# A change to a kernel

A Trainium2 kernel in Tile. Each change is traced through the code before it is run; then its result is given, and at the end why.

## The inputs

From the reference program:

~~~python
D_MODEL = 2048
BATCH = 1
SEQ = 256
DEPTH = 1
N_HEADS = 16
HEAD_DIM = D_MODEL // N_HEADS
N_KV_GROUPS = 4
GROUP_SIZE = N_HEADS // N_KV_GROUPS
Q_DIM = N_HEADS * HEAD_DIM
KV_DIM = N_KV_GROUPS * HEAD_DIM
CMP_LEN = 32
CMP_STRIDE = 16
SEL_BLOCK = 64
SEL_TOPN = 16
WINDOW = 512
Q_BLOCK = 64
SSM_CH = D_MODEL
SSM_GROUP = 16
SSM_NGROUPS = SSM_CH // SSM_GROUP
SSM_STATE = 64
DT_MIN = 1e-3
DT_MAX = 1e-1
D_FF = 4 * D_MODEL
EPS = 1e-6
NEG = -1e30
BIG = 1e6
PROJ_WIDTHS = [Q_DIM, KV_DIM, KV_DIM, KV_DIM, KV_DIM, KV_DIM, KV_DIM,
               3 * N_HEADS, SSM_CH, 2 * D_MODEL]
PROJ_COLS = sum(PROJ_WIDTHS)
PROJ_SPLITS = [int(v) for v in np.cumsum(PROJ_WIDTHS)[:-1]]
kernel_name = "hybrid_nsa_s5_gated_block"
~~~

The reference program's inputs, by name, type and shape:

~~~text
x: float32 [1, 256, 2048]
c: float32 [1, 2048]
w_ada: float32 [1, 2048, 12288]
b_ada: float32 [1, 12288]
g_mix: float32 [1, 2048]
w_in: float32 [1, 2048, 11312]
w_ck1: float32 [1, 32, 128, 128]
w_ck2: float32 [1, 128, 128]
pe_ck: float32 [1, 32, 128]
w_cv1: float32 [1, 32, 128, 128]
w_cv2: float32 [1, 128, 128]
pe_cv: float32 [1, 32, 128]
a_re: float32 [1, 128, 64]
a_im: float32 [1, 128, 64]
log_dt: float32 [1, 128]
b_re: float32 [1, 128, 64, 16]
b_im: float32 [1, 128, 64, 16]
c_re: float32 [1, 128, 16, 64]
c_im: float32 [1, 128, 16, 64]
d_skip: float32 [1, 2048]
w_glu: float32 [1, 2048, 2048]
b_glu: float32 [1, 2048]
w_out: float32 [1, 2048, 2048]
g_mlp: float32 [1, 2048]
w_up: float32 [1, 2048, 8192]
w_down: float32 [1, 8192, 2048]
g_final: float32 [2048]
~~~

## The kernel

This version passes the check below. Parts that the changes do not touch are left out, as marked.

~~~python
from contextlib import ExitStack
import numpy as np
import concourse.bass as bass
import concourse.tile as tile
from concourse import mybir
from concourse._compat import with_exitstack
FT = mybir.dt.float32
FR = mybir.dt.float32r
I32 = mybir.dt.int32
AF = mybir.ActivationFunctionType
OP = mybir.AluOpType
AX = mybir.AxisListType
D = 2048
SEQ = 256
NH = 16
HD = 128
EPS = 1e-6
MAGIC = 12582912.0
C_Q, C_KC, C_KS, C_VS, C_KW, C_VW, C_GT, C_SSM, C_GA, C_GB = (
    0, 2048, 3072, 3584, 4096, 4608, 5120, 5168, 7216, 9264)
# ... lines 21 to 27 stand in the diff
AS0, AS1 = 2, 13
FIN_GAP = 2
LD0, LD1, P10, P11, P1N, IDLE = 8, 12, 12, 8, 69, 3
# ... lines 31 to 37 stand in the diff
STK = 0
XL, XO = 1, 0
YL = 3
NORM = 1
TB0, TB1 = 4, 20
CY = (1, 2, 1)
LD2, PB, P1A = 52, 40, 38
CL0, CL1 = -30, -5
W_GB, W_GLU, W_OUT = (2, 16), (6, 10), (8, 0)
SQD = 2
YS = 6
VA, VB, VC = 2, 8, 10
KX = 20
IDLE2 = 2
KY = 0
CHUNKS = [(0, 2), (2, 4), (4, 8), (8, 12), (12, 16)]
LEAD, TAIL = 1, 3
PASS = (2, 3, 0, 1)
def constants():
    m = np.zeros((128, 464), np.float32)
    m[:, 0:128] = np.eye(128, dtype=np.float32)
    causal = np.where(np.arange(128)[None, :] <= np.arange(128)[:, None], 0.0, -1e30)
    end = np.arange(16) * 16 + 31
    ok0 = (end[None, :] <= np.arange(128)[:, None]) & (np.arange(16) < 15)[None, :]
    ok1 = (end[None, :] <= 128 + np.arange(128)[:, None]) & (np.arange(16) < 15)[None, :]
    m[:, 128:144] = np.where(ok0, 0.0, -1e30)
    m[:, 144:272] = causal
    m[:, 272:400] = causal
    m[:, 400:416] = np.where(ok1, 0.0, -1e30)
    m[:, 416:432] = ok0
    m[:, 432:448] = ok1
    m[0::32, 448] = 1.0
    m[:, 449] = 1.0
    return m
@with_exitstack
def block_kernel(ctx, tc, cst_in, x, c, w_ada, b_ada, g_mix, w_in, w_ck2, pe_ck,
                 w_cv2, pe_cv, a_re, a_im, log_dt, b_re, b_im, c_re, c_im, d_skip,
                 w_glu, b_glu, w_out, g_mlp, w_up, w_down, g_final,
                 l_ada1, l_ada2, l_ck1, l_cv1, l_gate, l_keys, l_vals, out):
    nc = tc.nc
    V, A, PE = nc.vector, nc.scalar, nc.tensor
    cp = ctx.enter_context(tc.tile_pool(name="const", bufs=1))
    rp = ctx.enter_context(tc.tile_pool(name="regions", bufs=1))
    wp = ctx.enter_context(tc.tile_pool(name="weights", bufs=1))
    sp = ctx.enter_context(tc.tile_pool(name="staging", bufs=1))
    pp_ = ctx.enter_context(tc.tile_pool(name="psum", bufs=1, space=bass.MemoryType.PSUM))
    dp = ctx.enter_context(tc.tile_pool(name="scratch", bufs=1, space=bass.MemoryType.DRAM))
    def bank(tag):
        return pp_.tile([128, 512], FT, tag=tag, name=tag)
    def pair_bank():
        return pp_.tile([128, 2, 512], FT, tag="T12", name="T12")
    def stage():
        return sp.tile([128, 512], FT, tag="st", name="st", bufs=ST)
    def big4():
        return sp.tile([128, 1024], FT, tag="s4", name="s4", bufs=2)
    def region(tag, n):
        return rp.tile([128, n], FT, tag=tag, name=tag)
    def scratch(name, shape):
        return dp.tile(shape, FT, tag=name, name=name)
    def fr(ap):
        return ap.bitcast(FR)
    def copy(out, in_, scale=1.0):
        A.activation(out=out, in_=in_, func=AF.Copy, scale=scale)
    def tt(out, a, b, op):
        V.tensor_tensor(out=out, in0=a, in1=b, op=op)
    def ts(out, a, s1, op1, s2=None, op2=None):
        if s2 is None:
            V.tensor_scalar(out=out, in0=a, scalar1=s1, scalar2=None, op0=op1)
        else:
            V.tensor_scalar(out=out, in0=a, scalar1=s1, scalar2=s2, op0=op1, op1=op2)
    def stt(out, a, s, b, op0, op1):
        V.scalar_tensor_tensor(out=out, in0=a, scalar=s, in1=b, op0=op0, op1=op1)
    def split(src, hi, lo):
        copy(hi, src)
        tt(lo, src, hi.bitcast(FT), OP.subtract)
    cst = cp.tile([128, 464], FT, name="cst")
    ident = cst[:, 0:128]
    m0 = cst[:, 128:400]
    m1c = cst[:, 400:416]
# ... lines 117 to 124 left out
    gmlp_c, bglu_c, dskip_c, gfin_c = (cols2[:, 16 * i:16 * i + 16] for i in range(4))
# ... lines 126 to 129 left out
    gt1_c, sh2_c, sc2_c, gt2_c = (ada2[:, 16 * i:16 * i + 16] for i in range(4))
    s2 = cp.tile([128, 16], FT, name="s2")
    hb = cp.tile([128, 16], FT, name="hb")
    rbc = cp.tile([128, 256], FT, name="rbc")
# ... lines 134 to 156 left out
    units = []
# ... lines 158 to 160 left out
    def defer(n, fn):
        later.setdefault(now[0] + n, []).append(fn)
# ... lines 163 to 168 left out
    class Unit:
# ... lines 170 to 176 left out
        def prep(self):
            if self.gemm:
                w = self.width
                self.hi = hi_tile()[:, :w]
                copy(self.hi, self.raw[:, :w])
# ... lines 182 to 188 left out
    def run_units(bgs):
        n = len(units)
# ... lines 191 to 197 left out
        gemms = np.cumsum([u.gemm for u in units])
# ... lines 199 to 201 left out
        for i, u in enumerate(units):
            now[0] = u.index = i
            while loaded < min(n, i + (RAW - 2 if at_least(i) else RAW)):
                units[loaded].load()
                loaded += 1
            u.prep()
# ... lines 208 to 241 left out
    def gemm_pass(src, col0, kts, ncol, k_first, k_last, xs, banks, finish, xprep=None, halves=None,
# ... lines 243 to 254 left out
        def run(u, kt0):
# ... lines 256 to 261 left out
            for j in range(ncol // 128):
                o = made["b"][j // 2][:, (j % 2) * 256:(j % 2) * 256 + 256]
                for w, k0 in held:
                    for t in range(per):
                        kt = k0 + t
                        xh, xl = w.xs if w.xprep else (xs[0][:, kt, :], xs[1][:, kt, :])
                        at = slice(t * ncol + j * 128, t * ncol + j * 128 + 128)
                        first, last = kt == kts[0], kt == kts[-1]
# ... lines 270 to 272 left out
                        PE.matmul(out=o, lhsT=w.lo[:, at], rhs=xh, start=False, stop=last, skip_group_check=True)
# ... lines 274 to 282 left out
    def wide_pass(src, col0, pairs, finish):
        made, res = {}, []
        def run(u, k0):
            if k0 == 0:
                made["b"] = [bank(t) for t in BA]
            for j in range(4):
                o = made["b"][j]
                for t in range(2):
                    xp = pairs(k0 + t)
                    at = slice(512 * t + 128 * j, 512 * t + 128 * j + 128)
# ... lines 293 to 311 left out
    def ada1_units(ci):
# ... lines 313 to 315 left out
        for vi, off in enumerate((A_SC1, A_SH1)):
            hold = {}
            for c0 in range(0, w, 256):
                for t0 in range(0, 16, 4):
                    def run(u, t0=t0, c0=c0, vi=vi, hold=hold):
# ... lines 321 to 323 left out
                        if t0 == 12 and c0 + 256 == w:
                            st = stage()
                            copy(st[:, :w], hold["ps"][:, :w])
                            defer(1, lambda: ada1_cols(ci, vi, st))
                    res.append(Unit(four_k(off + k0 * 128 + c0, t0), run, gemm=False))
        return res
    def ada1_cols(ci, vi, st):
        k0, k1 = chunks[ci]
        n = k1 - k0
        ps = bank("T0" if vi == 0 else "T3")
        for j in range(n):
            PE.matmul(out=ps[:, j:j + 1], lhsT=st[:, j * 128:j * 128 + 128], rhs=sel, start=True, stop=True)
        if vi == 0:
            tt(s1[:, k0:k1], ps[:, :n], bada_c[:, 16 + k0:16 + k1], OP.add)
            stt(s1[:, k0:k1], s1[:, k0:k1], 1.0, gmix_c[:, k0:k1], OP.add, OP.mult)
        else:
            tt(sh1[:, k0:k1], ps[:, :n], bada_c[:, k0:k1], OP.add)
            for k in range(k0, k1, 2):
                defer(NORM * (k - k0) // 2, lambda k=k: norm_to(xT, s1, sh1, uh, ul, (k, k + 1)))
    def norm_to(src, s, sh, hi, lo, kts, row=rbc):
        t = {}
        for kt in kts:
# ... lines 346 to 348 left out
            stt(t[kt], src[:, kt, :], s[:, kt:kt + 1], row, OP.mult, OP.mult)
            A.activation(out=hi[:, kt, :], in_=t[kt], func=AF.Identity, bias=sh[:, kt:kt + 1], scale=1.0)
        for kt in kts:
            stt(lo[:, kt, :], t[kt], sh[:, kt:kt + 1], hi[:, kt, :].bitcast(FT), OP.add, OP.subtract)
# ... lines 353 to 395 left out
        ps = bank("A0")
# ... lines 397 to 400 left out
    def x_chain(xs, r2):
# ... lines 402 to 415 left out
        rms_row(bank("A0"))
        ps = bank("A1")
# ... lines 418 to 424 left out
    def rstd(o, ssum, t, rooted=False):
# ... lines 426 to 428 left out
        stt(t, o, -0.5, o, OP.mult, OP.mult)
        tt(t, t, ssum, OP.mult)
        stt(o, t, 1.5, o, OP.add, OP.mult)
    def v_exp(o, src, s):
# ... lines 433 to 436 left out
        stt(r, k, -0.693359375, r, OP.mult, OP.add)
        yield
        stt(r, k, 2.12194440e-4, r, OP.mult, OP.add)
# ... lines 440 to 476 left out
    def s5_prep():
# ... lines 478 to 490 left out
        stt(r, n, -1.5703125, ait, OP.mult, OP.add)
        stt(r, n, -4.837512969970703125e-4, r, OP.mult, OP.add)
        yield
        stt(r, n, -7.54978995489188216e-8, r, OP.mult, OP.add)
# ... lines 495 to 509 left out
        stt(co, r2, -0.5, co, OP.mult, OP.add)
# ... lines 511 to 515 left out
        stt(n, q, -4.0, n, OP.mult, OP.add)
# ... lines 517 to 566 left out
        stt(q2i, lr, 2.0, li, OP.mult, OP.mult)
# ... lines 568 to 582 left out
        ps = half()
# ... lines 584 to 680 left out
    def s5_lambda():
        dm = un["dm"]
        em = tmp.rearrange("p (r q n) -> p r q n", r=2, q=64)
        for qh in range(2):
            qs = slice(32 * qh, 32 * qh + 32)
# ... lines 686 to 771 left out
    def s5_outputs():
# ... lines 773 to 780 left out
        for ct in range(16):
# ... lines 782 to 787 left out
            for j in range(4):
                b = slice(32 * j, 32 * j + 32)
                PE.matmul(out=ps[b, 0:128], lhsT=k0[b, ct * 32:ct * 32 + 32], rhs=u[b, ct, 0, :],
                          start=True, stop=False, tile_position=(32 * j, 32 * j), skip_group_check=True)
            for r_ in range(2):
                for j in range(4):
                    b = slice(32 * j, 32 * j + 32)
                    PE.matmul(out=ps[b, 1:128], lhsT=cm[1][:, r_, 4 * ct + j, :], rhs=xt[:, r_, j, 0:127],
                              start=False, stop=r_ == 1, tile_position=(0, 32 * j), skip_group_check=True)
            for r_ in range(2):
                for j in range(4):
                    b = slice(32 * j, 32 * j + 32)
# ... lines 800 to 803 left out
            stt(st, uf, dskip_c[:, ct:ct + 1], ps[:, 0:256], OP.mult, OP.add)
# ... lines 805 to 810 left out
    def vs_units():
        made = {}
        def run(u, kt):
# ... lines 814 to 816 left out
            for t in range(2):
                xh, xl = uh[:, kt, t * 128:t * 128 + 128], ul[:, kt, t * 128:t * 128 + 128]
                for s in range(2):
                    o = made["b"][2 * t + s]
                    at = slice(512 * s, 512 * s + 512)
# ... lines 822 to 829 left out
    def gate_unit():
        def run(u):
# ... lines 832 to 846 left out
            defer(1, fin)
# ... lines 848 to 855 left out
    def proj_units(col0, dst, kt0, func, scale, wide):
# ... lines 857 to 859 left out
        for g in range(4):
            def finish(b, ps, g=g):
# ... lines 862 to 867 left out
                if b % 2:
# ... lines 869 to 872 left out
                    defer(1, rest)
            res += wide_pass(w_in[0], col0 + 512 * g, pairs, finish)
        return res
    def ada2_units(vec, half, tag):
        off = (A_GT1, A_SH2, A_SC2, A_GT2)[vec] + 1024 * half
        hold = {}
        def run(u, kt):
            if kt == 0:
                hold["a"] = big4()
                ts(hold["a"], u.raw, cond[:, 0:1], OP.mult)
            else:
                stt(hold["a"], u.raw, cond[:, kt:kt + 1], hold["a"], OP.mult, OP.add)
            if kt == 15:
                defer(FIN_GAP, fin1)
        def fin1():
            ps = bank(tag)
            for i in range(2):
                PE.matmul(out=ps[32 * i:32 * i + 32, :], lhsT=ones32, rhs=hold["a"][:, 512 * i:512 * i + 512],
                          start=True, stop=True, tile_position=(0, 32 * i))
            hold["s"] = stage()
            copy(hold["s"][0:64], ps[0:64, :])
            defer(FIN_GAP, fin2)
        def fin2():
            ps = bank(tag)
            for j in range(4):
                PE.transpose(ps[:, 64 * j:64 * j + 64], hold["s"][0:64, 128 * j:128 * j + 128], ident[0:64, 0:64])
            k0 = 16 * vec + 8 * half
            bk = 32 + 16 * vec + 8 * half
            tt(ada2[:, k0:k0 + 8].rearrange("p (h j) -> p h j", h=2),
               ps[:, 0:256].rearrange("p (j h n) -> p h j n", j=4, h=2)[:, :, :, 0],
               bada_c[:, bk:bk + 8].rearrange("p (h j) -> p h j", h=2), OP.add)
            if vec == 2 and half == 1:
                stt(s2, sc2_c, 1.0, gmlp_c, OP.add, OP.mult)
        return [Unit([(lambda r: r, w_ada[0, kt * 128:(kt + 1) * 128, off:off + 1024])],
                     lambda u, k=kt: run(u, k), gemm=False) for kt in range(16)]
    rows = {}
    def row_units():
        def place():
            r = region("RB1", 4096)
            rows["g"], rows["f"] = r[:, 0:2048], r[:, 2048:4096]
            nc.gpsimd.dma_start(out=rows["g"], in_=b_ada[:, A_GT2:A_GT2 + D].to_broadcast([128, D]))
            nc.gpsimd.dma_start(out=rows["f"], in_=g_final.rearrange("(o n) -> o n", o=1).to_broadcast([128, D]))
        def half_units(half):
            off = A_GT2 + 1024 * half
            hold = {}
            def run(u, kt):
                if kt == 0:
                    if half == 0:
                        place()
                    hold["a"] = big4()
                    ts(hold["a"], u.raw, cond[:, 0:1], OP.mult)
                else:
                    stt(hold["a"], u.raw, cond[:, kt:kt + 1], hold["a"], OP.mult, OP.add)
                if kt == 15:
                    defer(FIN_GAP, lambda: fin_(0))
            def fin_(i):
                ps = bank("T3")
                PE.matmul(out=ps, lhsT=ones, rhs=hold["a"][:, 512 * i:512 * i + 512], start=True, stop=True)
                o = rows["g"][:, 1024 * half + 512 * i:1024 * half + 512 * i + 512]
                tt(o, ps, o, OP.add)
                if i == 0:
                    defer(FIN_GAP, lambda: fin_(1))
            return [Unit([(lambda r: r, w_ada[0, kt * 128:(kt + 1) * 128, off:off + 1024])],
                         lambda u, k=kt: run(u, k), gemm=False) for kt in range(16)]
        return half_units(0) + half_units(1)
    def ada2_pe_units(vec, quarter):
        hold = {}
        def run(u, j, half):
            hold[half] = u.raw
            if half == 0:
                return
            if j == 0:
                hold["s"] = big4()[:, 0:512]
            ps = bank("T3")
            for kt in range(16):
                r = hold[kt // 8].rearrange("p (k n) -> p k n", k=8)
                q = 32 * (kt % 4)
                PE.matmul(out=ps[q:q + 32, 0:128], lhsT=cond[:, kt:kt + 1].to_broadcast([128, 32]),
                          rhs=r[:, kt % 8, :], start=kt < 4, stop=kt >= 12, tile_position=(0, q))
            copy(hold["s"][:, 128 * j:128 * j + 128], ps[:, 0:128])
            if j == 3:
                defer(1, fin)
        def fin():
            ps = bank("T3")
            for j in range(4):
                PE.transpose(ps[:, 128 * j:128 * j + 128], hold["s"][:, 128 * j:128 * j + 128], ident)
            k0 = 16 * vec + 4 * quarter
# ... lines 960 to 967 stand in the diff
    at = {}
    def attn_setup():
        r = region("RX", 16384)
        at["r"] = r
        at["q"] = r[:, 0:4096].rearrange("p (h t) -> p h t", h=16)
        at["v"] = r[:, 4096:6144].rearrange("p (t s n) -> p t s n", t=2, s=2)
        at["K"] = r[:, 6144:8256].rearrange("p (g n) -> p g n", g=4)
        at["m"] = r[:, 8256:12352].rearrange("p (h t) -> p h t", h=16)
        at["free"] = r[:, 12352:16384]
        for i, n in enumerate(("tA", "tB")):
            at[n] = region(f"RB{i}", 4096).rearrange("p (h t) -> p h t", h=16)
        nc.sync.dma_start(out=at["K"][:, :, 0:16], in_=d_kc.rearrange("p (g n) -> p g n", g=4))
        vc = cp.tile([128, 512], FT, tag="k0", name="vc")
        nc.sync.dma_start(out=vc[0:32], in_=d_vc)
        at["vc"] = vc.rearrange("p (g n) -> p g n", g=4)
        for g in range(4):
            hs_ = slice(4 * g, 4 * g + 4)
            nc.sync.dma_start(out=at["q"][:, hs_, :], in_=d_q[:, hs_, :])
            for s in range(2):
                nc.sync.dma_start(
                    out=at["K"][:, g, 16:528].rearrange("p (t s n) -> p t s n", t=2, s=2)[:, :, s, :],
                    in_=d_k[:, 4 * s + g, :].rearrange("p (t n) -> p t n", t=2))
            yield
            nc.sync.dma_start(out=at["v"][:, :, :, 128 * g:128 * g + 128], in_=d_v[:, :, :, 128 * g:128 * g + 128])
            nc.sync.dma_start(out=at["tA"][:, hs_, :], in_=d_g[:, hs_, :])
            yield
            yield
    def load_tb():
        for g in range(4):
            hs_ = slice(4 * g, 4 * g + 4)
            nc.sync.dma_start(out=at["tB"][:, hs_, :], in_=d_g[:, 16 + 4 * g:20 + 4 * g, :])
            yield
    cz = {}
    czr = part[3]
    def compress_setup():
        cz["w2"] = czr[:, 0:256]
        pe = czr[0:64, 256:384]
        nc.gpsimd.dma_start(out=pe[0:32], in_=pe_ck[0])
        nc.gpsimd.dma_start(out=pe[32:64], in_=pe_cv[0])
        nc.gpsimd.dma_start(out=cz["w2"][:, 0:128], in_=w_ck2[0])
        nc.gpsimd.dma_start(out=cz["w2"][:, 128:256], in_=w_cv2[0])
        yield
        ps = bank("T0")
        PE.transpose(ps[:, 0:64], pe, ident[0:64, 0:64])
        pet = czr[:, 384:448]
        V.tensor_copy(out=pet, in_=ps[:, 0:64])
        yield
        mv = rx[:, 0:3840].rearrange("p (s v o g n) -> p s v o g n", s=2, v=2, o=16, g=4)
        tk = part[2].rearrange("p (k t) -> p k t", k=8)
        for s in range(2):
            for v in range(2):
                pb = pet[:, 32 * s + 16 * v:32 * s + 16 * v + 16]
                for g in range(4):
                    tt(mv[:, s, v, :, g, :].rearrange("p o n -> p n o"),
                       tk[:, 4 * s + g, 16 * v:16 * v + 240].rearrange("p (n l) -> p n l", l=16),
                       pb.unsqueeze(1).to_broadcast([128, 15, 16]), OP.add)
                    if g % 2:
                        yield
        cz["t"] = mv
    def compress_units():
        hold = {}
        res = []
        for l0 in range(0, 32, 8):
            for s, w in enumerate((l_ck1, l_cv1)):
                def run(u, l0=l0, s=s):
                    hold[s] = u
                    if s == 0:
                        return
                    if l0 == 0:
                        hold["ps"] = bank("T0")
                    ps = hold["ps"]
                    for l in range(l0, l0 + 8):
                        for i in range(2):
                            wl = hold[i].raw.rearrange("p (l e) -> p l e", l=8)[:, l - l0, :]
                            v, o = l // 16, l % 16
                            xs_ = cz["t"][:, i, v, o].rearrange("p g n -> p (g n)")
                            PE.matmul(out=ps[64 * i:64 * i + 60, 0:128], lhsT=xs_, rhs=wl, start=l == 0, stop=l == 31,
                                      tile_position=(0, 64 * i), skip_group_check=True)
                    if l0 == 24:
                        fin1()
                res.append(Unit([(lambda r: r, w[l0 // 8])], run, gemm=False))
        def fin1():
# ... lines 1050 to 1056 left out
            defer(1, lambda: fin2(hid, hv))
        def fin2(hid, hv):
# ... lines 1059 to 1064 left out
            defer(1, lambda: fin3(ht, hv, kc))
# ... lines 1066 to 1078 left out
    def attention():
# ... lines 1080 to 1149 left out
        def values(h):
# ... lines 1151 to 1153 left out
            hd = slice(128 * g, 128 * g + 128)
# ... lines 1155 to 1159 left out
            stt(m[:, h, :], at["tA"][:, h, :], 1.0, ps[:, 0:256], OP.add, OP.mult)
        for h in range(NH + 1):
            if h < NH:
                scores(h)
            if h:
                turn1(h - 1)
                turn2(h - 1)
            if h < NH:
                exps(h)
            yield
            if h < NH:
                weigh(h)
            if h:
                values(h - 1)
            yield
    def glu_units():
        res = []
        ry = {}
        def xs_of(kt0):
            if "h" not in ry:
                ry["h"], ry["l"] = uh, ul
                ry["n"] = 0
            while ry["n"] < min(16, kt0 + 2):
                k = ry["n"]
                split(un["ys"][:, k, :], ry["h"][:, k, :], ry["l"][:, k, :])
                ry["n"] += 1
        un["split"] = xs_of
        class View:
            def __init__(self, key):
                self.key = key
            def __getitem__(self, i):
                xs_of(i[1] + YL)
                return ry[self.key][i]
        for g in range(4):
            def finish(b, ps, g=g):
                st = stage()
                ct = g * 4 + 2 * b
                for j in range(2):
                    A.activation(out=st[:, 256 * j:256 * j + 256], in_=ps[:, 256 * j:256 * j + 256], func=AF.Tanh,
                                 scale=0.5, bias=hb[:, ct + j:ct + j + 1])
                ys = un["ys"][:, ct:ct + 2, :].rearrange("p k t -> p (k t)")
                tb = at["tB"][:, ct:ct + 2, :].rearrange("p k t -> p (k t)")
                stt(st, st, 1.0, ys, OP.add, OP.mult)
                stt(tb, tb, 1.0, st, OP.add, OP.mult)
            us = gemm_pass(w_glu[0], 512 * g, list(range(16)), 512, True, True, (View("h"), View("l")), BA[:2], finish,
                           joint=J_GLU)
            res += us
        return res
    hs = {}
    def out_units():
        def slot(i):
            if "s" not in hs:
                hs["s"] = region("RB0", 4096)
            f = hs["s"]
            return fr(f[:, 512 * i:512 * i + 256]), fr(f[:, 512 * i + 256:512 * i + 512])
        res = []
        for g in range(2):
            made = {}
            def xprep(kt, g=g, made=made):
                for k in range(kt, min(16, kt + 1 + XO)):
                    if k not in made:
                        made[k] = hi, lo = slot(k % 8)
                        m2 = at["m"][:, k, :]
                        if g == 0:
                            stt(m2, at["tB"][:, k, :], 0.5, m2, OP.mult, OP.add)
                        copy(hi, m2, scale=0.5)
                        stt(lo, m2, 0.5, hi.bitcast(FT), OP.mult, OP.subtract)
                return made[kt]
            def finish(b, ps, g=g):
                if "h" not in hs:
                    hs["r"] = region("RS", 4096)
                    hs["h"] = hs["r"].rearrange("p (k t) -> p k t", k=16)
                acc = at["free"][:, 0:512]
                ct = g * 8 + 2 * b
                for j in range(2):
                    stt(hs["h"][:, ct + j, :], ps[:, 256 * j:256 * j + 256], gt1_c[:, ct + j:ct + j + 1],
                        at["q"][:, ct + j, :], OP.mult, OP.add)
                hv = hs["h"][:, ct:ct + 2, :].rearrange("p k t -> p (k t)")
                if g == 0:
                    defer(1, lambda: sumsq(hv, acc, ct == 0))
# ... lines 1240 to 1247 stand in the diff
            nc.gpsimd.dma_start(out=at["q"], in_=d_xT)
            old()
            defer(4, sqrt_table)
        res[0].prep = first
        return res
    def sqrt_table():
        A.activation(out=small[:, 6:7], in_=one, func=AF.Sqrt)
    sums = {}
    def sumsq(h, acc, first):
        if first:
            A.activation(out=acc, in_=h, func=AF.Square)
        else:
            st = stage()
            A.activation(out=st, in_=h, func=AF.Square)
            defer(1, lambda: tt(acc, acc, st, OP.add))
    def squares(b, h, acc, sq, turn=None):
        A.activation(out=sq, in_=h, func=AF.Square)
        if b == 0:
            sums["ps"], sums["sq"] = pair_bank(), []
        ps = sums["ps"][:, 0]
        def add(t, first=False, last=False):
            for j in range(2):
                for k in range(2):
                    PE.matmul(out=ps[:, k:k + 1], lhsT=t[:, 256 * j + 128 * k:256 * j + 128 * k + 128], rhs=one,
                              start=first and j == 0 and k == 0, stop=last and j == 1, skip_group_check=True)
        if b and b <= SQD:
            tt(acc, acc, sums["sq"][b - 1], OP.add)
        if turn:
            turn()
        if b == 3:
            add(acc, first=True)
            for t in sums["sq"][SQD:]:
                add(t)
            add(sq, last=True)
            sv = small[:, 0:2]
            ts(sv, ps[:, 0:2], 1.0 / D, OP.mult, EPS, OP.add)
            rstd(small[:, 2:4], sv, small[:, 4:6])
        sums["sq"].append(sq)
    def rms_row(ps):
        for t in range(2):
            PE.matmul(out=ps[:, t * 128:t * 128 + 128], lhsT=small[:, 2 + t:3 + t].to_broadcast([128, 128]),
                      rhs=ident, start=t == 0, stop=True, skip_group_check=True)
        copy(rbc, ps[:, 0:256])
        return ps[:, 0:256]
    u2 = {}
    def u2_start(row):
# ... lines 1294 to 1304 stand in the diff
    def up_units():
        res = []
        def pairs(kt):
            return fr(u2["r"]).rearrange("p (s k t) -> p k s t", s=2, k=16)[:, kt]
        class Part:
            def __init__(self, key):
                self.key = key
            def __getitem__(self, i):
                return u2[self.key][i]
        def first(b, ps):
            if "h" not in h1:
                h1["h"] = region("RX", 16384).rearrange("p (k t) -> p k t", k=64)
            o = h1["h"][:, 2 * b:2 * b + 2, :].rearrange("p k t -> p (k t)")
            A.activation(out=o, in_=ps, func=AF.Relu)
            defer(1, lambda: A.activation(out=o, in_=o, func=AF.Square))
        res += gemm_pass(w_up[0], 0, list(range(16)), 1024, True, True, (Part("h"), Part("l")), BA, first, joint=J_UP)
        for g in range(2, 16):
            def finish(b, ps, g=g):
                if b % 2 == 0:
                    h1["st"] = stage()
                st = h1["st"][:, 256 * (b % 2):256 * (b % 2) + 256]
                copy(st, ps[:, 256:512])
                tt(st, ps[:, 0:256], st, OP.add)
                if b % 2:
                    st = h1["st"]
                    ct = g * 4 + b - 1
                    o = h1["h"][:, ct:ct + 2, :].rearrange("p k t -> p (k t)")
                    defer(1, lambda: stt(o, st, 0.0, st, OP.max, OP.mult))
            res += wide_pass(w_up[0], 512 * g, pairs, finish)
        return res
    fin = {}
    def h_tokens():
        fin["u"] = region("RU", 8192)
        fin["h"] = fin["u"][:, 0:4096].rearrange("p (t n) -> p t n", t=2)
        fin["m"] = fin["u"][:, 4096:6144]
        for i in range(8):
            t, q = i // 4, i % 4
            ps = bank(("T0", "T3")[i % 2])
            for j in range(4):
                PE.transpose(ps[:, 128 * j:128 * j + 128], hs["h"][:, 4 * q + j, 128 * t:128 * t + 128], ident)
            copy(fin["h"][:, t, 512 * q:512 * q + 512], ps)
            yield
    def down_units():
        def slot(i):
            if "r" not in fin:
                fin["r"] = region("RB0", 4096)
            f = fin["r"]
            return fr(f[:, 512 * i:512 * i + 256]), fr(f[:, 512 * i + 256:512 * i + 512])
        res = []
        for g in range(2):
            made, held, acc = {}, [], {}
            def xprep(kt, made=made):
                for k in range(kt, min(64, kt + 1 + XL)):
                    if k not in made:
                        made[k] = slot(k % 8)
                        split(h1["h"][:, k, :], *made[k])
                return made[kt]
            def finish(t, c, ps):
                h = fin["h"][:, t, 512 * c:512 * c + 512]
                cs = slice(512 * c, 512 * c + 512)
                m = fin["m"][:, 512 * (2 * t + c % 2):512 * (2 * t + c % 2) + 512]
                if c < 2:
                    if t == 0:
                        tt(m, ps, rows["g"][:, cs], OP.mult)
                    else:
                        copy(m, ps)
                    def rest():
                        if t == 1:
                            tt(m, m, rows["g"][:, cs], OP.mult)
                        tt(h, m, h, OP.add)
                    def square():
                        A.activation(out=m, in_=h, func=AF.Square, accum_out=ssq[:, 4 * t + c:4 * t + c + 1])
                    defer(4 + 2 * (2 * t + c), rest)
                    defer(6 + 2 * (2 * t + c), square)
                    defer(14 + 2 * (2 * t + c), lambda: tt(h, h, rows["f"][:, cs], OP.mult))
                    return
# ... lines 1381 to 1400 stand in the diff
                ts(s_, s_, 1.0 / D, OP.mult, EPS, OP.add)
                A.activation(out=small[:, 4 + t:5 + t], in_=s_, func=AF.Sqrt)
            def roots(t):
                rstd(*(small[:, 2 * i + t:2 * i + t + 1] for i in (1, 0, 2)), rooted=True)
            def store(t, q):
                r_ = small[:, 2 + t:3 + t]
                v = fin["h"][:, t, 512 * q:512 * q + 512]
                if q >= 2:
                    stt(v, v, r_, rows["f"][:, 512 * q:512 * q + 512], OP.mult, OP.mult)
                else:
                    A.activation(out=v, in_=v, func=AF.Copy, scale=r_)
                nc.sync.dma_start(out=out[0, t * 128:t * 128 + 128, 512 * q:512 * q + 512], in_=v)
            def run(u, kt, g=g, held=held, acc=acc, finish=finish):
                if kt == 0:
                    acc["b"] = [bank(t) for t in BA]
                held.append((u, kt))
                if kt != 63 and 64 - kt <= J_DOWN[g]:
                    return
                for t in range(2):
                    for s_ in range(2):
                        o = acc["b"][2 * t + s_]
                        at_ = slice(512 * s_, 512 * s_ + 512)
                        for w, k in held:
                            xh, xl = (x_[:, 128 * t:128 * t + 128] for x_ in w.xs)
                            PE.matmul(out=o, lhsT=xh, rhs=w.hi[:, at_], start=k == 0, stop=False)
                            PE.matmul(out=o, lhsT=xl, rhs=w.hi[:, at_], start=False, stop=False)
                            PE.matmul(out=o, lhsT=xh, rhs=w.lo[:, at_], start=False, stop=k == 63)
                        if kt == 63:
                            finish(t, 2 * g + s_, o)
                held.clear()
            for kt in range(64):
                u_ = Unit([(lambda r: r, w_down[0, kt * 128:(kt + 1) * 128, 1024 * g:1024 * g + 1024])],
                          lambda u, k=kt, run=run: run(u, k), xprep=lambda k=kt, xprep=xprep: xprep(k))
                u_.joint = J_DOWN[g] > 1 and kt == 63
                res.append(u_)
        return res
    def weave(main, extra, tail=6, head=0):
        if not extra:
            return list(main)
        res, ie = [], 0
        for i, u in enumerate(main):
            res.append(u)
            want = max(0, min(len(extra), (i + 1 - head) * len(extra) // (len(main) - tail - head)))
            res += extra[ie:want]
            ie = want
        return res
    with tc.manual_schedule():
        units += ada1_units(0)
        for ci in range(1, len(chunks)):
            units += merge(ada1_units(ci), first_pass_units(ci - 1))
        units += first_pass_units(len(chunks) - 1)
        e2 = []
        for h in range(6):
            if h in ADA_PE:
                e2 += ada2_pe_units(h // 2, 2 * (h % 2)) + ada2_pe_units(h // 2, 2 * (h % 2) + 1)
            else:
                e2 += ada2_units(h // 2, h % 2, "T12")
        marks["vs"] = len(units)
        vs = vs_units()
        units += vs[:VA] + weave(vs[VA:VB], compress_units(), 0) + vs[VB:VC]
        marks["E"] = len(units)
        dist = iter(np.cumsum([0] + ADA2))
        def some(a=[next(dist)]):
            lo_, a[0] = a[0], next(dist)
            return e2[lo_:a[0]]
        units += weave(vs[VC:] + gate_unit(), some())
        marks["ga"] = len(units)
        units += weave(proj_units(C_GA, d_g, 0, AF.Tanh, 0.5, True), some())
        marks["q"] = len(units)
        units += weave(proj_units(C_Q, d_q, 0, AF.Copy, HD ** -0.5, True), some())
        marks["gb"] = len(units)
        units += weave(proj_units(C_GB, d_g, 16, AF.Tanh, 0.5, False), some(), *W_GB)
        marks["glu"] = len(units)
        units += weave(glu_units(), some(), *W_GLU)
        marks["out"] = len(units)
        units += weave(out_units(), some(), *W_OUT)
# ... lines 1477 to 1483 stand in the diff
        def at_(name, f, nxt):
            return int(marks[name] + f * (marks[nxt] - marks[name]))
        bgs = [
            dict(name="x", gen=x_chain(xs, r2), start=0, end=6, total=6, tick=True),
            dict(name="xw", gen=keep_x(), start=marks["vs"] - KX, end=marks["vs"] - KX, total=1),
            dict(name="ld", gen=s5_loads(), start=LD0, end=LD0, total=1, tick=True),
            dict(name="ld2", gen=s5_loads2(), start=LD1, end=LD2, total=4, tick=True),
            dict(name="p1", gen=s5_prep(), start=P10, end=PB, total=P1A, tick=True),
            dict(name="p2", gen=s5_operands(), start=PB + 1, end=marks["vs"] - P11, total=P1N + 4 * sum(CY) + IDLE + IDLE2, tick=True),
            dict(name="cmp", gen=compress_setup(), start=marks["vs"] - 2, end=marks["vs"] + 3, total=12),
            dict(name="lam", gen=s5_lambda(), start=marks["vs"] + EM0, end=marks["vs"] + EM1, total=12, tick=True),
            dict(name="keep", gen=s5_keep(), start=marks["vs"] + EM1 + 1, end=marks["E"] - 2, total=4, tick=True),
            dict(name="chan", gen=s5_channels(), start=marks["vs"] + U0, end=marks["vs"] + U1, total=4, tick=True),
            dict(name="stk", gen=s5_inputs(), start=marks["vs"] + KI, end=marks["vs"] + KI, total=1),
            dict(name="in", gen=(x_ for _ in range(1) for x_ in un["E"]), start=marks["E"] + 1, end=marks["ga"] - 1, total=16),
            dict(name="scan", gen=s5_scan(), start=marks["ga"], end=at_("gb", SCAN_END, "glu"), total=128),
            dict(name="mat0", gen=s5_matrices(0), start=marks["q"] + CL0, end=marks["q"] + CL1, total=4, tick=True),
            dict(name="mat1", gen=s5_matrices(1), start=marks["gb"] + CM0, end=marks["gb"] + CM1, total=4, tick=True),
            dict(name="outs", gen=s5_outputs(), start=at_("gb", SCAN_END, "glu") + 1, end=marks["glu"] - 1, total=17),
            dict(name="load", gen=attn_setup(), start=marks["glu"] + AS0, end=marks["glu"] + AS1, total=13),
            dict(name="tb", gen=load_tb(), start=marks["glu"] + TB0, end=marks["glu"] + TB1, total=4, tick=True),
            dict(name="ht", gen=h_tokens(), start=marks["down"] + 6, end=marks["down"] + 46, total=8),
            dict(name="attn", gen=attention(), start=marks["glu"] + ATTN_WAIT, end=marks["out"] - 2, total=34),
        ]
        run_units(bgs)
_INS = ["x", "c", "w_ada", "b_ada", "g_mix", "w_in", "w_ck1", "w_ck2", "pe_ck", "w_cv1", "w_cv2", "pe_cv",
        "a_re", "a_im", "log_dt", "b_re", "b_im", "c_re", "c_im", "d_skip", "w_glu", "b_glu", "w_out",
        "g_mlp", "w_up", "w_down", "g_final"]
def layouts(inputs):
    ada, w_in = np.asarray(inputs["w_ada"])[0], np.asarray(inputs["w_in"])[0]
    def both(c0, c1):
        return np.concatenate([w_in[:, c:c + 512].reshape(16, 128, 512) for c in (c0, c1)], axis=2)
    res = {
        "l_ada1": ada[:, :4096].reshape(4, 4, 128, 16, 256).transpose(3, 0, 2, 1, 4).reshape(16, 4, 128, 1024),
        "l_ada2": ada[:, 4096:10240].reshape(2, 8, 128, 48, 128).transpose(3, 0, 2, 1, 4).reshape(48, 2, 128, 1024),
    }
    for n in ("ck1", "cv1"):
        w = np.asarray(inputs["w_" + n])[0]
        res["l_" + n] = w.reshape(4, 8, 128, 128).transpose(0, 2, 1, 3).reshape(4, 128, 1024)
    res["l_gate"] = w_in[:, C_GT:C_GT + 48].reshape(16, 128, 48).transpose(1, 0, 2).reshape(128, 768)
    res["l_keys"] = both(C_KS, C_KW)
    res["l_vals"] = both(C_VS, C_VW)
    return res
def kernel(**inputs):
    import concourse.bacc as _bacc
    import concourse.tile as _tile
    from concourse import mybir as _mybir
    from concourse.bass_utils import run_bass_kernel_spmd as _run
    nc = _bacc.Bacc("TRN2", target_bir_lowering=False, num_devices=1, dynamic_dma_scratch_size=4096)
    arrays = {"in_cst_dram": constants()}
    for name in _INS:
        if name in ("w_ck1", "w_cv1"):
            continue
        arrays[f"in_{name}_dram"] = np.ascontiguousarray(inputs[name])
    for name, a in layouts(inputs).items():
        arrays[f"in_{name}_dram"] = np.ascontiguousarray(a)
    args = [nc.dram_tensor(n, a.shape, _mybir.dt.from_np(a.dtype), kind="ExternalInput").ap()
            for n, a in arrays.items()]
    o = nc.dram_tensor("out_0_dram", (1, SEQ, D), FT, kind="ExternalOutput").ap()
    with _tile.TileContext(nc) as tc:
        block_kernel(tc, *args, o)
    r = _run(nc, [arrays], core_ids=[0])
    return r.results[0]["out_0_dram"]
~~~

## The check

Each version is built for the chip and then run in the instruction-level simulator with its race detector on. The run must end, and the outputs must be finite and agree with the reference within bounds. A version can fail by a data race, a semaphore race, a deadlock, NaN or inf, wrong values, a read of memory that it has not written, or a refusal by the build. The simulator fills memory that was never written with NaN and refuses most reads of bytes that still belong to an earlier tile. Tile gives a tile its slot at its first write; tiles of one tag take their slots in the order in which the code first writes them, while other ready work may be reordered; a deadlock over slots is found when the kernel is built.

## Change 1, to the kernel above

~~~diff
--- before.py
+++ after.py
@@ -21,7 +21,7 @@
 A_SH1, A_SC1, A_GT1, A_SH2, A_SC2, A_GT2 = (i * D for i in range(6))
 RAW, HI, LO = 7, 3, 3
 SPLIT = 2
-ADA2 = [0, 16, 16, 16, 32, 16]
+ADA2 = [0, 16, 16, 16, 32, 0, 16]
 ADA_PE = (0, 1, 3, 4, 5)
 SCAN_END = 0.4
 ATTN_WAIT = 5
@@ -31,7 +31,7 @@
 J_P1, J_P1C = 1, 0
 J_PROJ, J_GLU, J_OUT, J_UP, J_DOWN = 1, 1, (1, 2), 1, (1, 3)
 UP_WAIT = 6
-U2_AHEAD = 2
+RMS_GAP = 3
 ST = 3
 CM0, CM1 = 3, 12
 EM0, EM1, U0, U1, KI = 1, 7, 9, 11, 12
@@ -960,8 +960,9 @@
             V.tensor_reduce(out=ada2[:, k0:k0 + 4], in_=ps.rearrange("p (j g n) -> p j g n", j=4, g=4)[:, :, :, 0],
                             axis=AX.X, op=OP.add)
             tt(ada2[:, k0:k0 + 4], ada2[:, k0:k0 + 4], bada_c[:, 32 + k0:36 + k0], OP.add)
-            if vec == 2 and quarter == 3:
-                stt(s2, sc2_c, 1.0, gmlp_c, OP.add, OP.mult)
+            if vec == 2:
+                q4 = slice(4 * quarter, 4 * quarter + 4)
+                stt(s2[:, q4], sc2_c[:, q4], 1.0, gmlp_c[:, q4], OP.add, OP.mult)
         return [Unit([(lambda r: r, l_ada2[4 * (4 * vec + quarter) + j, half])],
                      lambda u, j=j, half=half: run(u, j, half), gemm=False)
                 for j in range(4) for half in range(2)]
@@ -1240,8 +1241,7 @@
                 else:
                     squares(b, hv, acc, at["free"][:, 512 + 512 * b:1024 + 512 * b])
                     if b == 3:
-                        row = rms_row(sums["ps"][:, 1])
-                        u2_start(row)
+                        defer(RMS_GAP, lambda: u2_start(rms_row(sums["ps"][:, 1])))
             res += gemm_pass(w_out[0], 1024 * g, list(range(16)), 1024, True, True, None, BA, finish, xprep=xprep,
                              joint=J_OUT[g])
         def first(old=res[0].prep):
@@ -1294,11 +1294,8 @@
         u2["r"] = r = region("RU", 8192)
         u2["h"] = fr(r[:, 0:4096]).rearrange("p (k t) -> p k t", k=16)
         u2["l"] = fr(r[:, 4096:8192]).rearrange("p (k t) -> p k t", k=16)
-        for kt in range(0, 16, 2):
-            if kt < 2:
-                u2_tile(kt, row)
-            else:
-                defer(kt - U2_AHEAD, lambda kt=kt: u2_tile(kt, rbc))
+        u2_tile(0, row)
+        defer(1, lambda: u2_tile(2, rbc))
     def u2_tile(kt, row):
         norm_to(hs["h"], s2, sh2_c, u2["h"], u2["l"], (kt, kt + 1), row)
     h1 = {}
@@ -1381,20 +1378,19 @@
                 tt(m, ps, rows["g"][:, cs], OP.mult)
                 tt(h, m, h, OP.add)
                 A.activation(out=m, in_=h, func=AF.Square, accum_out=ssq[:, 4 * t + c:4 * t + c + 1])
+                if (t, c) == (0, 3):
+                    mean(0)
                 if (t, c) == (1, 2):
-                    mean(0)
+                    roots(0)
+                    store(0, 0)
+                    store(0, 1)
                 if (t, c) == (1, 3):
-                    roots(0)
+                    store(0, 3)
                     mean(1)
-                    store(0, 3)
+                    store(0, 2)
                     roots(1)
-                    store(0, 0)
-                    store(1, 3)
-                    store(0, 1)
-                    store(1, 2)
-                    store(1, 0)
-                    store(0, 2)
-                    store(1, 1)
+                    for q in (0, 3, 1, 2):
+                        store(1, q)
             def mean(t):
                 s_ = small[:, t:t + 1]
                 V.tensor_reduce(out=s_, in_=ssq[:, 4 * t:4 * t + 4], axis=AX.X, op=OP.add)
@@ -1477,7 +1473,16 @@
         marks["up"] = len(units)
         up = up_units()
         up[0].lo_first = up[1].lo_first = True
-        units += up[:UP_WAIT] + weave(up[UP_WAIT:], row_units())
+        last = some()
+        def ahead(u, kt):
+            old = u.prep
+            def prep():
+                old()
+                u2_tile(kt, rbc)
+            u.prep = prep
+        for kt in range(4, 16, 2):
+            ahead(up[kt - 1], kt)
+        units += up[:2] + last[:8] + weave(up[2:UP_WAIT + 5], last[8:], 1) + weave(up[UP_WAIT + 5:], row_units())
         marks["down"] = len(units)
         units += down_units()
         xs, r2 = prelude()
~~~

### Trace

1. The hunks, in order.
   - `ADA2` goes from six entries to seven, with a 0 inserted before the last 16. It indexes slices of `e2`.
   - `U2_AHEAD` goes away and `RMS_GAP = 3` arrives.
   - `ada2_pe_units.fin` writes `s2` four columns per quarter instead of all sixteen after quarter 3.
   - The last `out_units` finish defers `rms_row` and `u2_start` by 3. This touches PSUM pair T12, `rbc` and region RU.
   - `u2_start` makes tile 0, then tile 2 one index later. The rest are left to other code.
   - `down_units.finish` moves `mean`, `roots` and `store`. It touches `ssq`, `small`, `fin["h"]` and the output.
   - The up phase takes 16 ada2 units (`last`), wraps the `prep` of `up[3], up[5] ... up[13]`, and starts `row_units` after `up[10]`.

2. Are all 96 units of `e2` still used once? `cumsum([0]+ADA2)` gives 0, 0, 16, 32, 48, 80, 80, 96, and the default argument takes the first 0. Six existing calls give [0:0], [0:16], [16:32], [32:48], [48:80] and [80:80]. The seventh, `last = some()`, gives [80:96]. `h = 5` is in `ADA_PE`, so these are vec 2, quarters 2 and 3, eight units each. In the out phase the empty list meets `if not extra: return list(main)`, and no division occurs. The count holds.

3. `s2` by quarter. For vec 2, quarter q, `k0 = 32 + 4q`. `tt(ada2[:, k0:k0 + 4], ...)` writes `sc2_c` columns 4q to 4q+3, which `q4` names. Quarters 0 and 1 come from `e2[64:80]`, in the glu phase; quarters 2 and 3 now fall in the up phase. All operands are SBUF [128, 4] tiles, legal for this Vector instruction. `sh2` is vec 1, units [32:64], finished by the glu phase.

4. The unit order in the up phase, with L the last out unit: `up[0]` = L+1, `up[1]` = L+2, `last[0..7]` = L+3 to L+10. The weave has 9 main units, 8 extras, tail 1 and head 0, so `want = (i+1)*8//8 = i+1`. That gives `up[2]` = L+11, `last[8]` = L+12, ... `up[9]` = L+25, `last[15]` = L+26, `up[10]` = L+27. `up[11]` = L+28 heads the final weave.

5. Is `s2` written before its readers? `u2_tile(8)` sits in the prep of `up[7]` (L+21) and reads columns 8, 9. Quarter 2 ends with `last[7]` at L+10; `defer(1, fin)` puts its write at L+11. `u2_tile(12)` is in the prep of `up[11]` at L+28 and needs columns 12, 13. Quarter 3 ends at L+26 and its `fin` lands at L+27. That is one index of margin if a non-gemm unit runs at its own index. With a lag of two indices the read would precede the write, and `s2` would be unwritten there. The run placement is in lines 208 to 241, left out. The tail of 1, which leaves `up[10]` between, fits a run at its own index.

6. Does `up[0]` read `u2["h"]` before `u2_start` makes it? If gemm units ran at their own index, `up[0]` would run at L+1 and the deferred start would come at L+3, too late. The passing code bears on this: the finish of the last out unit created RU, and `up[0].lo_first = up[1].lo_first = True` marks exactly two up units whose preparation is treated specially around it. `SPLIT = 2` and `gemms = np.cumsum([u.gemm for u in units])` fit a lag of two counted in gemm units. Under that lag the last out unit runs at the latest when `up[1]` is prepared, L+2. `u2_start` then runs by L+5 and tile 2 by L+6. `up[0]` runs only once `up[2]` is prepared, L+11. `up[:2] + last[:8]` is therefore filler for the gap. The deciding loop is unseen, but the printed pieces agree.

7. The later u2 tiles: tile kt is made in the prep of `up[kt-1]`, after `old()`, and consumed by `up[kt]`, with kt+1 used by `up[kt+1]`. For kt = 4: prep of `up[3]` at L+13, after tile 2, made by L+6. For kt = 8: prep of `up[7]`. For kt = 14: prep of `up[13]`. Each is emitted before the unit that reads it even with no lag. `ahead` binds `u`, `kt` and `old` per call. `rbc` was copied in `rms_row` by L+5. Every pair 0 to 14 is produced once, and `wide_pass` reads RU only from the seventeenth up unit.

8. PSUM between the squares and the deferred `rms_row`: `sums["ps"]` is T12 and stays live until `u2_tile(0, row)` reads it. The moved ada2 units use `bank("T3")`; the one printed `ada2_units` user of T12 is `e2[32:48]`, in gb. `rms_row` reads `small[:, 2:4]`, written by `rstd` in `squares`; no printed line overwrites it before L+5. T3 is then shared in turn by quarter fins, row fins and `h_tokens`, which starts at `marks["down"] + 6`. Tile orders the successive tiles.

9. Eight non-gemm units in a row with `RAW = 7`: does the raw tile of `up[1]` (L+2) block the load of L+9? That load can take the slot of `up[1]` only after `up[1]`'s raw readers, the hi copy and the lo subtraction. If lo were emitted after quarter 2's `fin` on the Vector queue, it would wait behind an instruction needing `last[7]`, which loads after L+9, and `up[1]`'s raw slot would stay held until then. `lo_first` on those two units points to an early lo, before the u2 work. The exact line is left out. The moved units hold only two raws at a time (`hold[half]`), consumed at the second.

10. Other pools. `big4` has two buffers. Quarter 2 takes one, quarter 3 one at `last[9]`, and row half 0 takes quarter 2's slot after its transposes at L+11. Row half 1 takes quarter 3's after L+27. RB1 is still placed by `place()`, later than before and after the last `tB` read in the out phase. The row weave has 117 main units less tail 6 for 32 extras, so `rows["g"]` is complete before down's `finish` reads it.

11. The down tail. The finishes for g = 1 come as (0,2), (0,3), (1,2), (1,3). `mean(0)` at (0,3) reads `ssq[:, 0:4]`: columns 0 and 1 come from squares deferred at most 8 indices into a 64-unit pass, column 2 from the previous finish, column 3 from the line just above. `roots(0)` at (1,2) reads `small[:, 0]` and `small[:, 4]`, both from `mean(0)`. `store(0,0)` and `store(0,1)` need the `rows["f"]` product, deferred at most 16 indices and long done. `store(0,3)`, `mean(1)`, `store(0,2)`, `roots(1)` and four t = 1 stores follow. All eight blocks are stored once, each after its root.

12. Weighing. Indexing, coverage, banks and stores close on printed lines. The riskiest new access is the read of `s2[:, 12:14]` in the prep of `up[11]`, closed by `defer(1, fin)` at L+27 when non-gemm units run at their own index. Next come the deferred `u2_start` against `up[0]` and the raw ring in step 9. Were one to fail, an unwritten read or a build deadlock would be first. The printed structure fits the lag that the change assumes, so the forecast is a pass.

Verdict before the run: it passes the check (chance of passing: 74 in 100).

### Result

The version passed the check. It also gave the right result on a Trainium2 chip.

## Why change 1 passed

A near version read memory that it had not written, or went out of bounds:

~~~text
RuntimeError: Attempt to read data for sbuf tensor s2_79 (id: 13) accessed memory that's uninitialized
~~~

From that version to this one:

~~~diff
--- before.py
+++ after.py
@@ -32,5 +32,4 @@
 J_PROJ, J_GLU, J_OUT, J_UP, J_DOWN = 1, 1, (1, 2), 1, (1, 3)
 UP_WAIT = 6
-U2_AHEAD = 2
 RMS_GAP = 3
 ST = 3
@@ -1296,9 +1295,6 @@
         u2["h"] = fr(r[:, 0:4096]).rearrange("p (k t) -> p k t", k=16)
         u2["l"] = fr(r[:, 4096:8192]).rearrange("p (k t) -> p k t", k=16)
-        for kt in range(0, 16, 2):
-            if kt < 2:
-                u2_tile(kt, row)
-            else:
-                defer(kt - U2_AHEAD, lambda kt=kt: u2_tile(kt, rbc))
+        u2_tile(0, row)
+        defer(1, lambda: u2_tile(2, rbc))
     def u2_tile(kt, row):
         norm_to(hs["h"], s2, sh2_c, u2["h"], u2["l"], (kt, kt + 1), row)
@@ -1479,5 +1475,12 @@
         up[0].lo_first = up[1].lo_first = True
         last = some()
-        assert len(last) == 16
+        def ahead(u, kt):
+            old = u.prep
+            def prep():
+                old()
+                u2_tile(kt, rbc)
+            u.prep = prep
+        for kt in range(4, 16, 2):
+            ahead(up[kt - 1], kt)
         units += up[:2] + last[:8] + weave(up[2:UP_WAIT + 5], last[8:], 1) + weave(up[UP_WAIT + 5:], row_units())
         marks["down"] = len(units)
~~~

The easiest break is reading `s2` before the ada2 quarter that writes it. `fin` now writes four columns per quarter, and quarters 2 and 3 run in the up phase.

The near version made its tiles with `defer(kt - U2_AHEAD, ...)`. With L the index of the last out unit and the trace's two-gemm lag, `u2_start` falls by L+5, so kt = 12 falls by L+15. Quarter 3 ends with `last[15]` at L+26 and its `defer(1, fin)` at L+27, so columns 12 to 15 were still unwritten. The message names `s2_79` but no reader: likely kt = 8, which falls by L+11, the index of quarter 2's `fin`.

In the base kernel the same loop was safe, because all of `s2` was written before `u2_start`, from ada2 units in the out phase.

Here `ahead(up[kt - 1], kt)` ties each tile to an up unit placed after its quarter: kt = 8 to the prep of `up[7]` at L+21, kt = 12 to `up[11]` at L+28. Each still precedes `up[kt]`, its consumer.

The rule comes from the message and the stated check: reading memory never written, as with `s2` here, is in most cases refused. The lag and the order within an index rest on left-out lines.

The trace in hindsight. Step 5 decided it: it set the read of `s2` at L+28 against its write at L+27, and step 12 named that read the riskiest; it is the hazard that the near version's message shows. Steps 5, 6 and 9 rested on left-out lines of `run_units` and `Unit`. The pass settles that every `s2` read follows its write, that `u2_start` comes in time for `up[0]`, and that the raw ring does not deadlock at build. It does not reveal the exact lag.

To carry over. When the producer of a per-column table is moved later in a software schedule, compare the index of every consumer with the index at which its own columns are written; a delay counted from some other event does not follow the move.
